# A change to a kernel

A Trainium2 kernel in raw Bass. Each change is traced through the code before it is run; then its result is given, and at the end why.

## The inputs

From the reference program:

~~~python
D_MODEL = 1024
BATCH = 1
SEQ = 512
DEPTH = 2
N_EVEN = (DEPTH + 1) // 2
N_ODD = DEPTH // 2
HEAD_DIM = 64
D_CONV_A = D_MODEL // 2
N_FOX_HEADS = (D_MODEL // 2) // HEAD_DIM
D_FOX = N_FOX_HEADS * HEAD_DIM
SHORT_CONV_WIDTH = 3
CONFORMER_CONV_WIDTH = 31
BLOCK_Q = 128
_FF_RAW = -(-8 * D_MODEL // 3)
D_FF = -(-_FF_RAW // 256) * 256
RMS_EPS = 1e-6
LN_EPS = 1e-5
OFF_GB = 0
OFF_GC = OFF_GB + D_CONV_A
OFF_XA = OFF_GC + D_CONV_A
OFF_Q = OFF_XA + D_CONV_A
OFF_K = OFF_Q + D_FOX
OFF_V = OFF_K + D_FOX
OFF_F = OFF_V + D_FOX
D_IN_EVEN = OFF_F + N_FOX_HEADS
N_A_LAYERS = DEPTH // 2
N_B_LAYERS = DEPTH - N_A_LAYERS
HG_EXPAND = 128
HG_HEADS = D_MODEL // HG_EXPAND
HG_DV = D_MODEL // HG_HEADS
HG_CHUNK = 32
ATT_HEAD_DIM = 64
ATT_Q_HEADS = D_MODEL // ATT_HEAD_DIM
ATT_KV_HEADS = 2
ATT_GROUP = ATT_Q_HEADS // ATT_KV_HEADS
WINDOW = 128
D_FF_2 = 2816
CONV_WIDTH = 3
EPS = 1e-6
F32 = jnp.float32
_drawn_inputs = setup_inputs
def setup_inputs(seed=0):
    out = dict(first_inputs(seed))
    for name, value in second_inputs(seed + 1).items():
        if name != "x":
            out[name + "_2"] = value
    return out
def setup_inputs(seed=0):
    import zlib
    import numpy as np
    out = dict(_drawn_inputs(seed))
    spreads = {}
    factors = {'b_pw1': 4.04,
     'ln_b': 4.315,
     'hg_norm_2': 6.962,
     'hg_lb_logits_2': 8.0,
     'hg_out_norm_2': 8.0,
     'kv_norm_2': 8.0,
     'attn_norm_2': 8.0,
     'attn_sinks_2': 8.0,
     'ffn_norm_2': 5.213,
     'ffn_conv_b_2': 8.0,
     'final_norm_2': 2.837}
    for name, (base, spread) in spreads.items():
        noise = np.random.default_rng([zlib.crc32(name.encode()), seed]).standard_normal(out[name].shape)
        drawn = base * np.exp(spread * noise) if base else spread * noise
        out[name] = __import__('jax').numpy.asarray(drawn.astype(out[name].dtype))
    for name, factor in factors.items():
        out[name] = (out[name] * factor).astype(out[name].dtype)
    return out
~~~

## The kernel

This version passes the check below. Parts that the changes do not touch are left out, as marked.

~~~python
from contextlib import ExitStack
import concourse.bass as bass
from concourse import mybir
F32 = mybir.dt.float32
F32R = mybir.dt.float32r
U32 = mybir.dt.uint32
ALU = mybir.AluOpType
ACT = mybir.ActivationFunctionType
AX_X = mybir.AxisListType.X
P = 128
T = 512
D = 1024
KC = D // P
TT = T // P
FF = 2816
FC = FF // P
FOX_HEADS, FOX_DIM = 8, 64
FOX_HALVES = (((0, (0, 3)), (1, (1, 2))), ((1, (1, 2)), (0, (3,))), ((0, (3,)), (1, (2,))), ((0, (3,)),))
HG_HEADS = 8
SWA_HEADS, SWA_DIM, WINDOW = 16, 64, 128
SHORT_TAPS, LONG_TAPS, FFN_TAPS = 3, 31, 3
RMS_EPS, LN_EPS = 1e-6, 1e-5
LOW_ROW = 32
NEVER = -1e30
LEVELS = (1, 2, 4, 8, 16, 32, 64)
FINE = 6
RING = 4
AHEAD = 3
HALF = FC // 2
PHASES = 4
SHIFTS = 16
CHANNELS = P // SHIFTS
GROUPS = P // CHANNELS
TAPS = SHIFTS - PHASES
STEPS = 3
COLS = T // PHASES
LEAD = 32
LAGS = SHIFTS // PHASES
REACH = COLS + (STEPS - 1) * TAPS // PHASES
LONG = REACH + LAGS - 1
# ... lines 41 to 48 stand in the diff
DVE_SLOTS = 2
HT = T // 2
PAIRS = KC // 2
SLOT_PARTS = (
    ("a_q", 4), ("a_k", 4), ("a_v", 4), ("a_conv", 12), ("a_out", 8), ("a_ffn_in", 2 * FC), ("a_ffn_out", FC),
    ("b_in", 16), ("b_out", 8), ("b_ffn_in", 2 * FC), ("b_ffn_out", FC),
    ("c_fq", 16), ("c_i", 8), ("c_g", 8), ("c_out", 8), ("c_ffn_in", 2 * FC), ("c_ffn_out", FC),
    ("d_kv", 2), ("d_q", 8), ("d_out", 8), ("d_ffn_in", 2 * FC), ("d_ffn_out", FC),
)
def starts(parts):
    at, out = 0, {}
    for name, n in parts:
        out[name] = at
        at += n
    return out, at
SLOT, N_SLOTS = starts(SLOT_PARTS)
VEC_PARTS = (
    ("mix_pre", 16), ("mix_post", 16), ("ffn_pre", 16), ("ffn_post", 16),
    ("w_forget", KC * FOX_HEADS), ("b_forget", 1), ("short_conv", SHORT_TAPS * 4),
    ("b_pw1", 16), ("w_dw", LONG_TAPS * KC), ("b_dw", KC), ("ln_g", KC), ("ln_b", KC), ("b_pw2", KC),
    ("hg_norm", KC), ("lb_logits", 2 * KC), ("hg_out_norm", 1), ("kv_norm", KC), ("attn_norm", KC),
    ("sinks", SWA_HEADS), ("ffn_norm_2", 2 * KC), ("ffn_conv_w", 2 * FFN_TAPS * FC), ("ffn_conv_b", 2 * FC),
    ("final_norm", KC),
)
VEC, N_VEC = starts(VEC_PARTS)
STATS = ("a_pre", "a_post", "a_fpre", "a_fpost", "b_pre", "b_post", "b_fpre", "b_fpost",
         "c_pre", "c_fpre", "d_pre", "d_fpre", "final")
DIRECT = ("c_head",)
# ... lines 77 to 101 left out
def conformer_order():
    items = []
    for c in range(KC):
        items.append(("slot", 2 * c))
        if c > CONV_LAG:
            items.append(("spread", c - CONV_LAG - 1))
        items += [("slot", 2 * c + 1), ("gated", c)]
        if c >= CONV_LAG:
            items.append(("conv", c - CONV_LAG))
    for c in range(KC - CONV_LAG, KC - 1):
        items += [("conv", c), ("spread", c - 1)]
    return items + [("spread", KC - 2), ("conv", KC - 1), ("spread", KC - 1)]
def build(nc, weights, vectors, squares, select_d, masks_d, x_t, out_t):
    with ExitStack() as ctx:
        def sb(name, shape, dt, where=ctx):
            return where.enter_context(nc.sbuf_tensor(name, shape, dt))
# ... lines 118 to 124 left out
        with ExitStack() as landing:
            raw = sb("raw", [P, RING, D], F32, landing)
        w_lo = sb("w_lo", [P, RING, D], F32R)
        w_hi = sb("w_hi", [P, RING, D], F32R)
        sq = sb("sq", [P, 2, T], F32)
        ut = sb("ut", [P, 2, T], F32)
        acc = sb("acc", [P, T], F32)
# ... lines 132 to 135 left out
        ones = sb("ones", [P, P], F32)
        small = sb("small", [P, 64], F32)
        shifted_gain = sb("shifted_gain", [P, KC], F32)
        rs_tok = sb("rs_tok", [P, TT], F32)
        eps = sb("eps", [P, 2], F32)
        with ExitStack() as fox:
            aq = sb("aq", [P, 4, 2, T], F32R, fox)
            ak_hi = sb("ak_hi", [P, 4, 2, T], F32R, fox)
            ak_lo = sb("ak_lo", [P, 4, 2, T], F32R, fox)
            av = sb("av", [P, TT, 512], F32, fox)
            az = sb("az", [P, T + SHORT_TAPS - 1], F32, fox)
            ap = sb("ap", [P, TT, T], F32, fox)
            with ExitStack() as early:
                wf_hi = sb("wf_hi", [P, KC, P // FOX_HEADS, FOX_HEADS], F32R, early)
                wf_lo = sb("wf_lo", [P, KC, P // FOX_HEADS, FOX_HEADS], F32R, early)
            apt = sb("apt", [P, TT, T], F32, fox)
            ac2 = sb("ac2", [P, T], F32R, fox)
            causal = sb("causal", [P, P], F32R, fox)
            ident_r = sb("ident_r", [P, P], F32R, fox)
            select = sb("select", [P, FOX_HEADS], F32R, fox)
            acat_hi = sb("acat_hi", [P, KC, T], F32R, fox)
            acat_lo = sb("acat_lo", [P, KC, T], F32R, fox)
        with ExitStack() as conf:
            by = sb("by", [P, KC, T], F32, conf)
            bshift = sb("bshift", [P, T], F32, conf)
            bsum = sb("bsum", [P, T], F32, conf)
            bmean = sb("bmean", [P, T], F32, conf)
            bvar = sb("bvar", [P, T], F32, conf)
            by_hi = sb("by_hi", [P, KC, T], F32R, conf)
            with ExitStack() as gated:
# ... lines 166 to 177 stand in the diff
                cq = sb("cq", [P, HG_HEADS, T], F32, qk)
                ck = sb("ck", [P, HG_HEADS, T], F32, qk)
            ccat_hi = sb("ccat_hi", [P, KC, T], F32R, hgrn)
            ccat_lo = sb("ccat_lo", [P, KC, T], F32R, hgrn)
            cf = sb("cf", [P, HG_HEADS, T], F32, hgrn)
            cv = sb("cv", [P, TT, D], F32, hgrn)
            cg = sb("cg", [P, KC, T], F32, hgrn)
            ca = sb("ca", [P, 4, T], F32, hgrn)
            ct1 = sb("ct1", [P, 4, T // 2], F32, hgrn)
            ct2 = sb("ct2", [P, 4, T // 4], F32, hgrn)
            rs_head = sb("rs_head", [P, T], F32, hgrn)
            cmask = sb("cmask", [P, len(LEVELS), T // 2], F32, hgrn)
        with ExitStack() as swa:
            dq = sb("dq", [P, 2, 2, T], F32R, swa)
            dk_hi = sb("dk_hi", [P, 2, T], F32R, swa)
            dk_lo = sb("dk_lo", [P, 2, 2, T], F32R, swa)
            dv = sb("dv", [P, TT, P], F32, swa)
            ds_ = sb("ds", [P, 2, TT, 2, 2 * WINDOW], F32, swa)
            dist = sb("dist", [P, 2 * WINDOW], F32, swa)
            dpt = sb("dpt", [P, TT, T], F32, swa)
            dcat_hi = sb("dcat_hi", [P, KC, T], F32R, swa)
            dcat_lo = sb("dcat_lo", [P, KC, T], F32R, swa)
        with ExitStack() as ffn:
            hid_hi = sb("hid_hi", [P, FC, T], F32R, ffn)
            hid_lo = sb("hid_lo", [P, FC, T], F32R, ffn)
            gconv = sb("gconv", [P, 2, T], F32, ffn)
        banks = ctx.enter_context(nc.psum_tensor("bank", [P, 8, T], F32))
        bank = [banks[:, i, :] for i in range(8)]
        STAT, TOK_STAT = bank[4], bank[5]
        agc, ay, ac = sq[:, 0, :], sq[:, 1, :], acc[0:FOX_HEADS, :]
        raw_landed = [sem(f"raw_landed{j}") for j in range(RING)]
        hi_ready, w_ready, slot_done = sem("hi_ready"), sem("w_ready"), sem("slot_done")
# ... lines 210 to 234 left out
        mask_step, y_kept, spread_full = sem("mask_step"), sem("y_kept"), sem("spread_full")
        bz_kept = sem("bz_kept")
        bz4_landed = [sem(f"bz4_landed{j}") for j in range(CONV_RING)]
        shift_full, shift_ready, b_sums, b_squares, mean_full, mean_ready, msq_ready, var_full, var_ready, xc_ready, yn_ready = (
            sem(n) for n in ("shift_full", "shift_ready", "b_sums", "b_squares", "mean_full", "mean_ready", "msq_ready",
                             "var_full", "var_ready", "xc_ready", "yn_ready"))
# ... lines 241 to 283 left out
        def ffn_full(eng, l, n):
# ... lines 285 to 287 left out
            else:
                eng.wait_ge(slot_done, SLOT[f"{l}_ffn_out"] + HALF * (half + 1))
            return bank[4 * (1 - half) + c]
        gated_dram = nc.dram_tensor("gated_dram", (CONV_RING, GROUPS, CHANNELS * PHASES, LONG), F32).ap()
        block = ctx.enter_context(nc.Block())
        @block.sync
        def _(sp):
# ... lines 295 to 308 left out
            sp.dma_start(ap[:, 0, 0:P], squares[:, P:2 * P]).then_inc(consts_landed, 16)
            sp.dma_start(select_raw, select_d).then_inc(consts_landed, 16)
            def loads(a, b):
                with sp.Fori(a // RING, b // RING) as i:
                    for j in range(RING):
                        sp.wait_ge(slot_done, RING * (i - 1) + j + 1)
                        sp.dma_start(raw[:, j, :], weights[bass.ds(RING * i + j, 1)].rearrange("o p n -> p (o n)"))\
                          .then_inc(raw_landed[j], 16)
            def load_next(s):
                sp.wait_ge(slot_done, s - RING + 1)
                load(s, s % RING, s)
            def load_taps():
                sp.wait_ge(taps_zeroed, 1)
                for i in range(SHIFTS):
                    a, r = i // PHASES, i % PHASES
                    k0, k1 = max(0, FIRST - i), min(WINDOW_TAPS, LONG_TAPS + FIRST - i)
                    tap = i + k0 - FIRST
                    of = vectors[:, VEC["w_dw"] + tap * KC:VEC["w_dw"] + (tap + k1 - k0) * KC].rearrange("(g c) n -> c g n", c=CHANNELS)
                    to = bwv[32 * a + r:32 * a + 32:PHASES, :, k0:k1, :].rearrange("c g k n -> c g (k n)")
                    sp.dma_start(to, of).then_inc(taps_landed, 16)
            def shift_gated(c):
                b = c % CONV_RING
                sp.wait_ge(bz_ready, c + 1)
                sp.dma_start(gated_dram[b].rearrange("g (c r) j -> (g c) r j", r=PHASES), bz[:, c % 2, :, :]).then_inc(bz_kept, 16)
                sp.wait_ge(bz_kept, 16 * (c + 1))
                if c >= CONV_RING:
                    sp.wait_ge(conv_full, TILES * (c - CONV_RING + 1))
                for a in range(LAGS):
# ... lines 337 to 346 stand in the diff
                shift_gated(c)
            last = first + RING + 2 * KC
            for s in range(last, last + -last % RING):
                load_next(s)
            loads(last + -last % RING, N_SLOTS - N_SLOTS % RING)
            for n in range(N_SLOTS - N_SLOTS % RING, N_SLOTS):
                load_next(n)
            for c in range(KC):
                if c in POOL_LAST:
                    sp.wait_ge(yp_ready, POOL_LAST.index(c) + 1)
                else:
                    sp.wait_ge(y_ready, DVE_LAST.index(c) + 1)
                sp.dma_start(out_t[:, c, :], m[:, c, :]).then_inc(y_stored, 16)
# ... lines 360 to 366 stand in the diff
                pool.wait_ge(scaled_out, c + 1)
                pool.tensor_tensor(m[:, c, :], m[:, c, :], rs[:, :], ALU.mult).then_inc(yp_ready, 1)
        @block.tensor
        def _(pe):
            def product(out, wh, wl, xh, xl, start, stop):
                pe.matmul(out, wh, xh, start=start, stop=False)
                pe.matmul(out, wh, xl, start=False, stop=False)
                return pe.matmul(out, wl, xh, start=False, stop=stop)
            def weight(part, j, k, n=P):
                return part[:, j, k * n:(k + 1) * n]
            def chunk(s, i, out, xh, xl, ready=None, ks=range(KC)):
                j = s % RING
                pe.wait_ge(w_ready, s + RING * i + 1)
                for k in ks:
                    if ready:
                        ready(k)
                    last = product(out, weight(w_hi, j, k), weight(w_lo, j, k), xh[:, k, :], xl[:, k, :],
                                   k == 0, k == KC - 1)
                if ks[-1] == KC - 1:
                    last.then_inc(slot_done, 1)
            def two_chunks(s, outs, xh, xl, ready, ready_hi=None):
                pe.wait_ge(w_ready, s + 2)
                for k in range(KC):
                    if k == 0 and ready_hi:
                        ready_hi()
                        for w in (w_hi, w_lo):
                            for e in range(2):
                                pe.matmul(outs[e][:, :], weight(w, (s + e) % RING, 0), xh[:, 0, :], start=w is w_hi, stop=False)
                        ready(0)
                        for e in range(2):
                            pe.matmul(outs[e][:, :], weight(w_hi, (s + e) % RING, 0), xl[:, 0, :], start=False, stop=False)
                        continue
                    ready(k)
                    for e in range(2):
                        j = (s + e) % RING
                        last = product(outs[e][:, :], weight(w_hi, j, k), weight(w_lo, j, k), xh[:, k, :], xl[:, k, :],
                                       k == 0, k == KC - 1)
                        if k == KC - 1:
                            last.then_inc(slot_done, 1)
            def token_major(s, banks, first, final, free=None):
                j = s % RING
                pe.wait_ge(w_ready, s + 1)
                for t in range(TT):
                    if free:
                        free(t)
                    for k in range(2):
                        xs = slice(t * P, (t + 1) * P)
                        kk = 2 * first + k
# ... lines 415 to 417 left out
                last.then_inc(slot_done, 1)
            def mean_square(name):
                if name == "final":
                    pe.wait_ge(acc_ready, ACC[name] + KC - 2)
                    pe.matmul(STAT[:, :], ones[:, :], acc[:, :], start=True, stop=False)
                    pe.wait_ge(sq_ready, SQ[name] + KC)
                    pe.matmul(STAT[:, :], ones[:, :], sq[:, (KC - 1) % 2, :], start=False, stop=True).then_inc(sum_full, 1)
                else:
                    pe.wait_ge(acc_ready, ACC[name] + KC - 1)
                    pe.matmul(STAT[:, :], ones[:, :], acc[:, :], start=True, stop=True).then_inc(sum_full, 1)
                if name in TOK:
                    for t in range(TT):
                        last = pe.matmul(TOK_STAT[:, t:t + 1], acc[:, t * P:(t + 1) * P], ones[:, 0:1], start=True, stop=True)
# ... lines 431 to 435 left out
            def half_chunk(s, half, out, xh, xl, ready=None, between=None):
                j = s % RING
# ... lines 438 to 446 left out
            def post_sums(stat, half):
                to = stat_bank(stat, half)[:, tokens(half)]
                pe.wait_ge(acc_ready, ACC[stat] + 3 + 4 * (half + 1))
                pe.matmul(to, ones[:, :], acc[:, tokens(half)], start=True, stop=True).then_inc(sum_full, 1)
            def halved_out(stat, part, xh, xl, ready, ready_hi=None):
# ... lines 452 to 459 left out
                for n in range(4):
                    half_chunk(s + 4 + n, 1, half_bank(stat, 1, n // 2)[:, tokens(n % 2)], xh, xl,
                               between=(lambda: post_sums(stat, 0)) if n == 1 else None).then_inc(slot_done, 1)
            def halved_in(stat, s):
                made, _, _, split = BOUNDARY[stat]
                for half in range(2):
                    for n in range(4):
# ... lines 467 to 471 left out
                        if half:
                            last.then_inc(slot_done, 1)
# ... lines 474 to 486 left out
            def feed_forward(l):
# ... lines 488 to 506 left out
                def back(half, n, i=0, first=False, final=False):
                    s = s1 + HALF * half + n
                    j = s % RING
                    pe.wait_ge(w_ready, s + RING * i + 1)
                    if half == 0:
                        pe.wait_ge(hid_ready, HID[l] + 2 * n + 2 * RING * i + 2)
                    for c in range(4):
                        for kk in range(2):
                            xs = [x[:, 2 * n + kk, :] if isinstance(i, int) else
                                  x[:, bass.ds(2 * RING * i + 2 * n + kk, 1), :].rearrange("p o t -> p (o t)")
                                  for x in (hid_hi, hid_lo)]
                            ws = [w[:, j, 512 * kk + P * c:512 * kk + P * (c + 1)] for w in (w_hi, w_lo)]
                            last = product(bank[4 * (1 - half) + c][:, :], *ws, *xs, first and kk == 0, final and kk == 1)
                        if final and c < 3:
                            last.then_inc(out_full, 1)
                    last.then_inc(slot_done, 1)
                def back_halved(n, halves, between=None):
                    s = s1 + HALF + n
                    j = s % RING
                    pe.wait_ge(w_ready, s + 1)
                    for c in range(4):
                        if between and c == 1:
                            between()
                        for kk in range(2):
                            ws = [w[:, j, 512 * kk + P * c:512 * kk + P * (c + 1)] for w in (w_hi, w_lo)]
                            for half in halves:
                                out = half_bank(f"{l}_fpost", half, c // 2)[:, tokens(c % 2)]
                                xh, xl = (x[:, 2 * n + kk, tokens(half)] for x in (hid_hi, hid_lo))
                                first, final = n == 0 and kk == 0 and c % 2 == 0, n == HALF - 1 and kk == 1
                                pe.matmul(out, ws[0], xh, start=first, stop=False, skip_group_check=True)
# ... lines 537 to 540 left out
                    if 1 in halves:
                        last.then_inc(slot_done, 1)
                for half in range(2):
# ... lines 544 to 553 left out
                    back(half, 0, first=True)
                    with pe.Fori(0, 2) as i:
                        for n in range(1, 1 + RING):
# ... lines 557 to 636 left out
            halved_in("a_fpost", SLOT["b_in"])
            def depthwise(c):
# ... lines 639 to 643 left out
                for i in range(GROUPS // TILES):
                    for q in range(STEPS):
                        at = q * TAPS // PHASES
                        for g in range(TILES):
                            last = pe.matmul(out[32 * g:32 * g + 32, i * COLS:(i + 1) * COLS], bw[:, b, TILES * i + g, q, :],
                                             bz4[:, b, TILES * i + g, at:at + COLS], start=(q == 0), stop=(q == STEPS - 1))
                            if q == STEPS - 1 and i == GROUPS // TILES - 1:
                                last.then_inc(conv_full, 1)
            def spread(c):
                pe.wait_ge(y_kept, c + 1)
                if c == 1:
                    pe.wait_ge(conv_made, 1)
                elif c > 1:
                    pe.wait_ge(xc_ready, c)
                for r in range(PHASES):
                    for i in range(GROUPS // TILES):
                        last = pe.matmul(bank[7][32 * i:32 * i + 32, r * COLS:(r + 1) * COLS], ident[:, PHASES - 1 - r::PHASES],
                                         ut[:, c % 2, i * COLS:(i + 1) * COLS], start=True, stop=True)
                        if r == PHASES - 1:
                            last.then_inc(spread_full, 1)
            for what, n in B_ITEMS:
                if what == "slot" and n >= 4:
                    pe.wait_ge(b_evac, n - 3)
                    chunk(SLOT["b_in"] + n, 0, bank[n % 4][:, :], u_hi, u_lo)
                    if n == 2 * CONV_LAG + 4:
                        pe.wait_ge(conv_made, 1)
                        pe.matmul(STAT[:, :], ones[:, :], by[:, 0, :], start=True, stop=True).then_inc(shift_full, 1)
                elif what == "conv":
                    depthwise(n)
                elif what == "spread":
                    spread(n)
            pe.wait_ge(shift_ready, 1)
# ... lines 676 to 686 stand in the diff
            for n in range(4, 16):
                pe.wait_ge(c_evac, n - 3)
                chunk(SLOT["c_fq"] + n, 0, bank[n % 4][:, :], u_hi, u_lo)
            def value_slot(n):
                def free(t):
                    if n == 0:
                        pe.wait_ge(c_evac, 2 * KC)
                    elif n == 4:
                        pe.wait_ge(i_evac, t + 1)
                token_major(SLOT["c_i"] + n, bank, n % 4, n % 4 == 3, free if n in (0, 4) else None)
            def gate_slot(n):
                if n < 2:
                    pe.wait_ge(co_evac, n + 1)
                else:
                    pe.wait_ge(g_evac, n - 1)
                chunk(SLOT["c_g"] + n, 0, bank[n % 2][:, :], u_hi, u_lo)
            def head_square(hd):
                pe.wait_ge(sq_ready, SQ["c_head"] + hd + 1)
                if hd < 4:
                    pe.wait_ge(co_evac, 4)
                    out = bank[2 + hd % 2]
                else:
                    pe.wait_ge(far_kept, 16)
                    out = bank[hd]
                if hd in (2, 3):
                    pe.wait_ge(rs_ln, RS["c_head"] + hd - 1)
                pe.matmul(out[:, :], ones[:, :], sq[:, hd % 2, :], start=True, stop=True).then_inc(sq_used, 1)
# ... lines 714 to 829 left out
            def window_values(c):
# ... lines 831 to 834 left out
                for n in range(TT):
                    pe.wait_ge(dpt_ready, 4 * c + n + 1)
                    first = 0 if n else 1
                    for kt in range(first, 2):
                        for e in range(2):
                            last = pe.matmul(o[64 * e:64 * e + 64, n * P:(n + 1) * P],
                                             dv[:, n - 1 + kt, 64 * kv:64 * kv + 64],
                                             dpt[:, n, (2 * kt + e) * P:(2 * kt + e + 1) * P],
                                             start=(kt == first), stop=(kt == 1))
# ... lines 844 to 878 left out
        def _(act):
            def log_table():
                act.preload_act_table_set("natural_log_exp_and_others")
            def high_part(s, i=0):
                j = s % RING
                act.wait_ge(raw_landed[j], 16 * i + 16 * (s // RING + 1))
                act.activation(w_hi[:, j, :], raw[:, j, :], ACT.Copy).then_inc(hi_ready, 1)
            def slot_over(s, i=0):
                act.wait_ge(slot_done, s + RING * i + 1)
                if s + AHEAD < N_SLOTS:
                    high_part(s + AHEAD, i)
            def square(name, c, src, bias=0.0):
# ... lines 891 to 895 left out
                act.activation(sq[:, c % 2, :], src, ACT.Square, bias=bias).then_inc(sq_ready, 1)
            def root(name, i=0, src=STAT, scale=1.0 / D, e=0, to=rs):
# ... lines 898 to 917 left out
            def first_slots(s, stat):
                for n in range(3):
                    slot_over(s + n)
# ... lines 921 to 924 left out
            def half_root(stat, half):
                n, t = RS[stat] + half, tokens(half)
                act.wait_ge(sum_full, SUM[stat] + half + 1)
                act.activation(rs[:, t], stat_bank(stat, half)[:, t], ACT.Ln, bias=eps[:, 0:1], scale=1.0 / D).then_inc(rs_ln, 1)
# ... lines 929 to 937 left out
            def keep_pair(stat, half, pair):
# ... lines 939 to 943 left out
                if stat == "b_post":
                    act.activation(sq[:, pair, 0:HT], src[:, 0:HT], ACT.Square, bias=col("b_pw2", n))
                    act.activation(sq[:, pair, HT:T], src[:, HT:T], ACT.Square, bias=col("b_pw2", n + 1)).then_inc(sq_ready, 1)
                else:
                    act.activation(sq[:, pair, :], src[:, :], ACT.Square).then_inc(sq_ready, 1)
# ... lines 949 to 956 left out
            def boundary(stat, last, s):
# ... lines 958 to 963 left out
                if "f" not in stat:
                    act.wait_ge(slot_done, s - 2)
# ... lines 966 to 974 left out
                act.wait_ge(slot_done, s)
# ... lines 976 to 982 left out
                slot_over(s + 1)
                root(split)
                slot_over(s + 2)
            def halved_out(stat, part):
                s = SLOT[part]
                for n in range(4):
                    act.wait_ge(slot_done, s + n + 1)
# ... lines 990 to 993 left out
            def feed_forward(l, second):
                s0, s1 = SLOT[f"{l}_ffn_in"], SLOT[f"{l}_ffn_out"]
                def pair(i, b, over=True):
                    j = 2 * i + b
                    if over:
                        slot_over(s0 + 2 * b, i)
# ... lines 1000 to 1008 left out
                    if over:
                        slot_over(s0 + 2 * b + 1, i)
# ... lines 1011 to 1013 left out
                slot_over(s0 + 3)
# ... lines 1015 to 1019 left out
            def way_back(l, half):
                s = SLOT[f"{l}_ffn_out"] + HALF * half
                with act.Fori(0, 2) as i:
                    for n in range(RING):
                        slot_over(s + n, i)
                for n in range(2 * RING, HALF - 1):
                    slot_over(s + n)
            def last_back(l, half):
                slot_over(SLOT[f"{l}_ffn_out"] + HALF * (half + 1) - 1)
            def halved_ffn_out(l):
# ... lines 1030 to 1034 left out
                for n in range(HALF - 4):
                    slot_over(s + HALF + n)
# ... lines 1037 to 1052 left out
            act.activation(ac2[:, :], ones[:, 0:1].to_broadcast([P, T]), ACT.Copy, scale=0.0).then_inc(zeroed, 1)
            first_slots(0, "a_pre")
            for n in range(8):
                if n >= 3:
                    slot_over(n)
# ... lines 1058 to 1071 left out
            slot_over(SLOT["a_v"])
# ... lines 1073 to 1075 left out
            for n in range(1, 4):
                slot_over(SLOT["a_v"] + n)
# ... lines 1078 to 1082 left out
            for hd in range(FOX_HEADS):
# ... lines 1084 to 1086 left out
                    after(act, pt_full, 4 * hd)
                    act.activation(ap[:, qb, 0:w], bank[4 + qb][:, 0:w], ACT.Exp, bias=nmax[:, i:i + 1],
                                   accum_out=rsum[:, i:i + 1]).then_inc(exp_ready, 1)
                def conv_over(n):
                    slot_over(SLOT["a_conv"] + n)
                    if n % 3 == 2:
                        high_of("a_gate", n // 3, acat_hi[:, n // 3, :])
                slots = range(hd * 12 // 8, (hd + 1) * 12 // 8)
                for n in slots[:-1]:
                    conv_over(n)
                for kt in range(TT):
                    act.wait_ge(pt_full, 4 * hd + kt + 1)
                    after(act, o_ready, 2 * hd)
                    act.activation(apt[:, kt, kt * P:T], bank[4 + kt][:, kt * P:T], ACT.Copy).then_inc(pt_ready, 1)
                conv_over(slots[-1])
                act.wait_ge(o_ready, 2 * hd + 2)
                to = acat_hi[rows_of(hd % 2), 4 + hd // 2, :].rearrange("p (b n) -> p b n", n=P)
                found = bank[3][:, :].rearrange("p (b n) -> p b n", n=P)
                for (_, dst), (r, src) in zip(halves_of(to), halves_of(found)):
                    act.activation(dst, src[r], ACT.Copy).then_inc(oh_ready, 1)
            log_table()
            halved_out("a_post", "a_out")
            feed_forward("a", None)
            halved_ffn_out("a")
            def square_made(c):
                act.wait_ge(xc_ready, c + 1)
                if c >= 2:
# ... lines 1114 to 1124 stand in the diff
                        square_made(KC - 2)
                    act.wait_ge(conv_full, TILES * (n + 1))
                    after(act, spread_full, TILES * (n - 1))
                    act.activation(ut[:, n % 2, :], bank[5 + n % 2][:, :], ACT.Copy).then_inc(y_kept, 1)
                elif what == "spread" and n == 0:
                    act.wait_ge(spread_full, TILES)
                    act.activation(by_phase(by[:, 0, :]), phase_bank(), ACT.Identity, bias=col("b_dw", 0)).then_inc(conv_made, 1)
                elif what == "spread" and n == 1:
                    act.wait_ge(shift_full, 1)
                    act.activation(bshift[:, :], STAT[:, :], ACT.Copy, scale=1.0 / P).then_inc(shift_ready, 1)
                elif what == "spread" and n < KC - 1:
                    square_made(n - 2)
            log_table()
            square_made(KC - 1)
            act.wait_ge(mean_full, 1)
            act.activation(bshift[:, :], STAT[:, :], ACT.Square, scale=1.0 / D).then_inc(msq_ready, 1)
            act.activation(bmean[:, :], STAT[:, :], ACT.Copy, scale=1.0 / D).then_inc(mean_ready, 1)
            act.wait_ge(var_ready, 1)
            root("b_var", src=bvar, scale=1.0, e=1)
            act.preload_act_table_set("silu_and_others")
            for c in range(KC):
                n, v = SPLIT["b_ln"] + c, VALUE["b_ln"] + c
                act.wait_ge(yn_ready, c + 1)
                act.wait_ge(u_ready, n - 1)
                for dst, done in ((by_hi[:, c, :], uh_ready), (ut[:, v % 2, :], ut_ready)):
                    act.activation(dst, by[:, c, :], ACT.Silu, bias=col("ln_b", c), scale=col("ln_g", c)).then_inc(done, 1)
            log_table()
# ... lines 1152 to 1159 left out
            for n in range(16):
                c = n // 2
                if 3 <= n < 15:
                    slot_over(SLOT["c_fq"] + n)
# ... lines 1164 to 1168 left out
            slot_over(SLOT["c_fq"] + 15)
            def value_over(n):
                if n % 4 < 3:
                    slot_over(SLOT["c_i"] + n)
                else:
                    half = slice(512 * (n // 4), 512 * (n // 4) + 512)
                    act.wait_ge(slot_done, SLOT["c_i"] + n + 1)
                    for t in range(TT):
                        act.activation(cv[:, t, half], bank[t][:, :], ACT.Copy, scale=rs_tok[:, t:t + 1]).then_inc(i_evac, 1)
                    slot_over(SLOT["c_i"] + n)
            def gate_over(n):
                slot_over(SLOT["c_g"] + n)
# ... lines 1181 to 1233 left out
            def add_over(l):
                for n in range(KC):
                    slot_over(SLOT[f"{l}_out"] + n)
# ... lines 1237 to 1246 left out
            slot_over(SLOT["d_kv"])
            act.wait_ge(slot_done, SLOT["d_kv"] + 2)
            scaled_input("d_q", "c_ffn")
            slot_over(SLOT["d_kv"] + 1)
# ... lines 1251 to 1272 left out
            slot_over(SLOT["d_q"])
            slot_over(SLOT["d_q"] + 1)
            window_exp(0)
            slot_over(SLOT["d_q"] + 2)
# ... lines 1277 to 1280 left out
            for c in range(KC):
# ... lines 1282 to 1290 left out
                if c + 3 < KC:
                    slot_over(SLOT["d_q"] + c + 3)
# ... lines 1293 to 1305 left out
        def _(dve):
            def low_part(s, i=0):
                j = s % RING
                dve.wait_ge(hi_ready, s + RING * i + 1)
# ... lines 1310 to 1324 left out
            def sum_squares(name, chunks=range(1, KC)):
                for c in chunks:
# ... lines 1327 to 1329 left out
                    dve.tensor_tensor(acc[:, :], sq[:, 0, :] if c == 1 else acc[:, :], sq[:, c % 2, :], ALU.add).then_inc(acc_ready, 1)
# ... lines 1331 to 1334 left out
            def add_pair(stat, half, pair):
                t = tokens(half)
                dve.wait_ge(sq_ready, SQ[stat] + 5 + 2 * half + pair)
                for i in range(2):
                    n = ACC[stat] + 3 + 4 * half + 2 * pair + i
                    dve.wait_ge(acc_ready, n if pair + i else ACC[stat] + 3)
                    dve.tensor_tensor(acc[:, t], acc[:, t], sq[:, pair, tokens(i)], ALU.add).then_inc(acc_ready, 1)
# ... lines 1342 to 1385 left out
            def add_out(l):
                for n in range(KC + 1):
                    if n < KC:
                        dve.wait_ge(slot_done, SLOT[f"{l}_out"] + n + 1)
# ... lines 1390 to 1410 left out
            def feed_forward(l, second):
# ... lines 1412 to 1414 left out
                def pair(i, b):
                    j = 2 * i + b
                    scaled = gconv if second is None else ut
                    dve.wait_ge(slot_done, s0 + 2 * j + 1)
# ... lines 1419 to 1435 left out
                    dve.wait_ge(slot_done, s0 + 2 * j + 2)
# ... lines 1437 to 1454 left out
            def way_back(l, half):
                s = SLOT[f"{l}_ffn_out"] + HALF * half
                with dve.Fori(0, 2) as i:
                    for n in range(RING):
                        low_over(s + n, i)
                for n in range(2 * RING, HALF - 1):
# ... lines 1461 to 1471 left out
            dve.memset(ones[:, :], 1.0).then_inc(consts_made, 1)
# ... lines 1473 to 1496 left out
            for n in range(8):
                dve.wait_ge(slot_done, n + 1)
# ... lines 1499 to 1507 left out
            for e in range(2):
                none = ones[rows_of(1 - e), 0:1].unsqueeze(2).to_broadcast([64, 4, T])
# ... lines 1510 to 1530 left out
            for hd in range(FOX_HEADS):
# ... lines 1532 to 1543 left out
                for n in range(hd * 12 // 8, (hd + 1) * 12 // 8):
                    c, kind = n // 3, n % 3
                    dve.wait_ge(slot_done, SLOT["a_conv"] + n + 1)
# ... lines 1547 to 1598 left out
            def sums(c):
                if c > 1:
                    dve.wait_ge(b_sums, c - 1)
                first = by[:, 0, :] if c == 1 else bsum[:, :]
                dve.tensor_tensor(bsum[:, :], first, by[:, c, :], ALU.add).then_inc(b_sums, 1)
            def squares_of(c):
                dve.wait_ge(sq_ready, SQ["b_var"] + c + 1)
                if c > 1:
                    dve.wait_ge(b_squares, c - 1)
                dve.tensor_tensor(acc[:, :], sq[:, 0, :] if c == 1 else acc[:, :], sq[:, c % 2, :], ALU.add).then_inc(b_squares, 1)
            def shifted(c):
                if c == 0:
                    dve.wait_ge(shift_ready, 1)
                    dve.tensor_tensor(by[:, 0, :], by[:, 0, :], bshift[:, :], ALU.subtract).then_inc(xc_ready, 1)
                    return
                dve.wait_ge(spread_full, TILES * (c + 1))
                dve.scalar_tensor_tensor(out=by_phase(by[:, c, :]), in0=phase_bank(), scalar=col("b_dw", c),
                                         in1=by_phase(bshift[:, :]), op0=ALU.add, op1=ALU.subtract).then_inc(xc_ready, 1)
            def tap_blocks(c):
                b = c % CONV_RING
                if c == 0:
                    dve.wait_ge(taps_landed, 16 * SHIFTS)
                    dve.wait_ge(mask_step, 4 + PHASES)
                if c >= CONV_RING:
                    dve.wait_ge(conv_full, TILES * (c - CONV_RING + 1))
                for q in range(STEPS):
                    full = [P, GROUPS, CHANNELS, PHASES]
                    ins = dve.tensor_tensor(bw[:, b, :, q, :].rearrange("p g (c r) -> p g c r", r=PHASES),
                                            bwv[:, :, TAPS * q:TAPS * q + PHASES, c].unsqueeze(2).to_broadcast(full),
                                            tap_mask[:, :, :].unsqueeze(1).to_broadcast(full), ALU.mult)
                ins.then_inc(bw_ready, 1)
            for what, n in B_ITEMS:
                if what == "slot":
                    dve.wait_ge(slot_done, SLOT["b_in"] + n + 1)
                    after(dve, bz_ready, n // 2 - 1)
# ... lines 1634 to 1641 stand in the diff
                    dve.wait_ge(b_evac, 2 * n + 1)
                    dve.wait_ge(b_sig, n + 1)
                    to = bz[:, n % 2, :, LEAD // PHASES:LEAD // PHASES + COLS].rearrange("p r j -> p j r")
                    value, gate = (ba[:, n % 2, i, :].rearrange("p (j r) -> p j r", r=PHASES) for i in range(2))
                    dve.scalar_tensor_tensor(out=to, in0=value, scalar=col("b_pw1", n), in1=gate, op0=ALU.add, op1=ALU.mult)\
                       .then_inc(bz_ready, 1)
# ... lines 1648 to 1668 stand in the diff
                dve.wait_ge(xc_ready, c + 1)
                dve.tensor_tensor(by[:, c, :], by[:, c, :], bmean[:, :], ALU.subtract).then_inc(xc_ready, 1)
            centred(0)
            centred(1)
            dve.wait_ge(rs_ready, RS["b_var"] + 1)
            for c in range(KC + 2):
                if c < KC:
                    dve.wait_ge(xc_ready, KC + c + 1)
                    dve.tensor_tensor(by[:, c, :], by[:, c, :], rs[:, :], ALU.mult).then_inc(yn_ready, 1)
                if c + 2 < KC:
                    centred(c + 2)
                if c >= 2:
                    low_of("b_ln", c - 2, by_lo[:, c - 2, :], by_hi[:, c - 2, :])
            halved_out("b_post", "b_out")
            feed_forward("b", None)
            halved_ffn_out("b")
            l0, l1, e0, e1 = col("lb_logits", 0, KC), col("lb_logits", KC, KC), small[:, 16:24], small[:, 24:32]
            lb, rest, top = small[:, 0:8], small[:, 8:16], small[:, 32:40]
            dve.tensor_tensor(top, l0, l1, ALU.max).then_inc(lb_step, 1)
            dve.wait_ge(lb_step, 1)
            dve.tensor_tensor(e0, l0, top, ALU.subtract).then_inc(lb_step, 1)
            dve.tensor_tensor(e1, l1, top, ALU.subtract).then_inc(lb_step, 1)
            dve.wait_ge(lb_step, 4)
            dve.tensor_tensor(top, e0, e1, ALU.add).then_inc(lb_step, 1)
            dve.wait_ge(lb_step, 5)
            dve.reciprocal(top, top).then_inc(lb_step, 1)
            dve.wait_ge(lb_step, 6)
# ... lines 1696 to 1700 left out
            for n in range(17):
                if n < 16:
                    c = n // 2
                    dve.wait_ge(slot_done, SLOT["c_fq"] + n + 1)
# ... lines 1705 to 1762 left out
            def gate_evac(n):
                dve.wait_ge(slot_done, SLOT["c_g"] + n + 1)
# ... lines 1765 to 1817 left out
            for e in range(2):
                none = ones[rows_of(1 - e), 0:1].unsqueeze(2).to_broadcast([64, 2, T])
# ... lines 1820 to 1828 left out
            def query_evac(n):
                dve.wait_ge(slot_done, SLOT["d_q"] + n + 1)
# ... lines 1831 to 1917 left out
    before = 0 if lv <= 1 else 2 + 6 * (lv - 2)
    return per_group * g + before + (pair + 1 if lv == 1 else 3 * pair + 2)
def kernel(**inputs):
# ... lines 1921 to 1924 left out
    def feature_slots(w):
        return w.reshape(KC, P, -1, P).transpose(2, 1, 0, 3).reshape(-1, P, D)
    def token_slots(w):
        return w.reshape(4, 2, P, -1, 512).transpose(3, 0, 2, 1, 4).reshape(-1, P, D)
    def woven(*parts):
        return np.stack(parts, 1).reshape(-1, P, D)
    def ffn(w_in, w_out):
        back = w_out.reshape(HALF, 2, P, 2, 512).transpose(3, 0, 2, 1, 4).reshape(-1, P, D)
# ... lines 1933 to 1936 left out
    hg = [w_hg[:, D * i:D * (i + 1)] for i in range(4)]
    slots = [feature_slots(part[3]), feature_slots(part[4]), token_slots(part[5]),
             woven(feature_slots(part[1]), feature_slots(part[2]), feature_slots(part[0])),
             feature_slots(a["w_out"][0]), *ffn(a["w_ffn_in"][0], a["w_ffn_out"][0]),
             woven(feature_slots(w_pw1[:, :D]), feature_slots(w_pw1[:, D:])), feature_slots(a["w_pw2"][0]),
# ... lines 1942 to 1947 left out
    assert weights.shape == (N_SLOTS, P, D)
# ... lines 1949 to 1983 left out
    return np.ascontiguousarray(out.transpose(1, 0, 2).reshape(D, T).T)[None]
~~~

## The check

Each version is built for the chip and then run in the instruction-level simulator with its race detector on. The run must end, and the outputs must be finite and agree with the reference within bounds. A version can fail by a data race, a semaphore race, a deadlock, NaN or inf, wrong values, a read of memory that it has not written, or a refusal by the build. The simulator fills memory that was never written with NaN and refuses most reads of bytes that still belong to an earlier tile.

## Change 1, to the kernel above

~~~diff
--- before.py
+++ after.py
@@ -41,8 +41,9 @@
 FIRST = LEAD - LONG_TAPS + 1 + PHASES - 1
 WINDOW_TAPS = (STEPS - 1) * TAPS + PHASES
 CONV_RING = 3
-CONV_LAG = 3
+CONV_LAG = 2
 TILES = P // 32
+TAPS_AT = 48
 LANDED = 16 * LAGS
 DVE_LAST, POOL_LAST = (0, 1, 3, 4, 6), (2, 5, 7)
 FIRST_TAPS = 3
@@ -166,12 +167,12 @@
                 bz = sb("bz", [P, 2, PHASES, LONG], F32, gated)
                 bz4 = sb("bz4", [P, CONV_RING, GROUPS, REACH], F32, gated)
                 bw = sb("bw", [P, CONV_RING, GROUPS, STEPS, 32], F32, gated)
-                bwv = sb("bwv", [P, GROUPS, WINDOW_TAPS, KC], F32, gated)
                 same = sb("same", [P, LAGS + 1, CHANNELS], F32, gated)
                 shift_of = sb("shift_of", [P, SHIFTS], F32, gated)
                 band = sb("band", [P, PHASES], F32, gated)
                 tap_mask = sb("tap_mask", [P, CHANNELS, PHASES], F32, gated)
                 ba = sb("ba", [P, 2, 2, T], F32, gated)
+                bwv = sb("bwv", [P, GROUPS, WINDOW_TAPS, KC], F32, gated)
             by_lo = sb("by_lo", [P, KC, T], F32R, conf)
         with ExitStack() as hgrn:
             with ExitStack() as qk:
@@ -337,10 +338,11 @@
                     of = gated_dram[b].rearrange("g m j -> m g j")[:, :, a:a + REACH]
                     sp.dma_start(bz4[32 * a:32 * a + 32, b, :, :], of).then_inc(bz4_landed[b], 16)
             first = SLOT["b_in"]
-            loads(RING, first - first % RING)
+            loads(RING, TAPS_AT)
+            load_taps()
+            loads(TAPS_AT, first - first % RING)
             for s in range(first - first % RING, first + RING):
                 load_next(s)
-            load_taps()
             for c in range(KC):
                 for s in (first + RING + 2 * c, first + RING + 2 * c + 1):
                     load_next(s)
@@ -360,7 +362,7 @@
             sp.wait_ge(y_stored, 16 * KC)
         @block.gpsimd
         def _(pool):
-            pool.wait_ge(slot_done, SLOT["b_in"])
+            pool.wait_ge(slot_done, SLOT["a_ffn_in"] + 4)
             pool.memset(bwv[:, :, :, :], 0.0).then_inc(taps_zeroed, 1)
             pool.wait_ge(rs_ready, RS["final"] + 1)
             for c in POOL_LAST:
@@ -676,11 +678,11 @@
             pe.wait_ge(b_sums, KC - 2)
             pe.matmul(STAT[:, :], ones[:, :], bsum[:, :], start=True, stop=False)
             pe.wait_ge(b_squares, KC - 2)
-            pe.matmul(bank[7][:, :], ones[:, :], acc[:, :], start=True, stop=False)
+            pe.matmul(bank[5][:, :], ones[:, :], acc[:, :], start=True, stop=False)
             pe.wait_ge(xc_ready, KC)
             pe.matmul(STAT[:, :], ones[:, :], by[:, KC - 1, :], start=False, stop=True).then_inc(mean_full, 1)
             pe.wait_ge(sq_ready, SQ["b_var"] + KC)
-            pe.matmul(bank[7][:, :], ones[:, :], sq[:, (KC - 1) % 2, :], start=False, stop=True).then_inc(var_full, 1)
+            pe.matmul(bank[5][:, :], ones[:, :], sq[:, (KC - 1) % 2, :], start=False, stop=True).then_inc(var_full, 1)
             halved_out("b_post", "b_out", by_hi, by_lo, normed_input("b_ln"), high_input("b_ln"))
             feed_forward("b")
             halved_in("b_fpost", SLOT["c_fq"])
@@ -1114,11 +1116,13 @@
                     act.wait_ge(b_squares, max(c - 2, 1))
                 act.activation(sq[:, c % 2, :], by[:, c, :], ACT.Square).then_inc(sq_ready, 1)
             for what, n in B_ITEMS:
-                if what == "slot" and n >= 3:
+                if what == "slot" and n % 2 == 0 and n >= 3:
                     slot_over(SLOT["b_in"] + n)
                 elif what == "gated":
                     act.wait_ge(b_evac, 2 * n + 2)
                     act.activation(ba[:, n % 2, 1, :], ba[:, n % 2, 1, :], ACT.Sigmoid, bias=col("b_pw1", KC + n)).then_inc(b_sig, 1)
+                    if n:
+                        slot_over(SLOT["b_in"] + 2 * n + 1)
                 elif what == "conv":
                     if n == KC - 1:
                         square_made(KC - 3)
@@ -1634,8 +1638,8 @@
                     dve.tensor_tensor(ba[:, n // 2 % 2, n % 2, :], bank[n % 4][:, :], rs[:, :], ALU.mult).then_inc(b_evac, 1)
                     if n % 2 == 0 and n:
                         low_over(SLOT["b_in"] + n)
-                    if n % 2 == 0 and n >= 4:
-                        tap_blocks(n // 2 - 2)
+                    if n % 2 == 0 and n:
+                        tap_blocks(n // 2 - 1)
                 elif what == "gated":
                     if n >= 2:
                         dve.wait_ge(bz_kept, 16 * (n - 1))
@@ -1648,21 +1652,21 @@
                     if n:
                         low_over(SLOT["b_in"] + 2 * n + 1)
                     if n == KC - 1:
-                        tap_blocks(KC - 2)
                         tap_blocks(KC - 1)
                 elif what == "spread" and n >= 1:
+                    if n >= 2:
+                        dve.wait_ge(xc_ready, n)
+                        sums(n - 1)
+                    if n >= 3:
+                        squares_of(n - 2)
+                    if n == KC - 1:
+                        squares_of(n - 1)
                     if n == 1:
                         shifted(0)
                     shifted(n)
-                    dve.wait_ge(xc_ready, n)
-                    if n >= 2:
-                        sums(n - 1)
-                    if n >= 3:
-                        squares_of(n - 2)
-            squares_of(KC - 2)
             dve.wait_ge(msq_ready, 1)
             dve.wait_ge(var_full, 1)
-            dve.scalar_tensor_tensor(out=bvar[:, :], in0=bank[7][:, :], scalar=1.0 / D, in1=bshift[:, :],
+            dve.scalar_tensor_tensor(out=bvar[:, :], in0=bank[5][:, :], scalar=1.0 / D, in1=bshift[:, :],
                                      op0=ALU.mult, op1=ALU.subtract).then_inc(var_ready, 1)
             dve.wait_ge(mean_ready, 1)
             def centred(c):
~~~

### Trace

1. Hunks in order.
- `CONV_LAG` 3 to 2, new `TAPS_AT = 48`: item order, and the `n == 2 * CONV_LAG + 4` trigger.
- `bwv` becomes the last buffer in `gated`: addresses of `same`, `shift_of`, `band`, `tap_mask`, `ba`, `bwv`.
- SP: `load_taps()` moves between `loads(RING, TAPS_AT)` and `loads(TAPS_AT, ...)`.
- Pool: memset waits `SLOT["a_ffn_in"] + 4` instead of `SLOT["b_in"]`.
- PE and DVE: variance sums move from bank 7 to bank 5.
- ACT: odd `slot_over` calls move into "gated".
- DVE: `tap_blocks` one chunk earlier; sums and squares go before `shifted(n)`.

2. Addresses, from the common base of fox, conf and ffn. conf: by 16384, four 2048s, by_hi 16384, total 40960. LONG=137, REACH=134, WINDOW_TAPS=28. bz 4384 ends at 45344, bz4 25728 at 71072, bw 18432 at 89504. The small masks (160+64+16+128, plus 16 of alignment) end at 89888, ba at 98080, bwv (16·28·8·4=14336) at 112416. The old total is the same, so space is unchanged.

3. Does the early memset hit live bytes? ffn is 45056+45056+4096=94208, so bwv at 98080 lies above it. In fox, acat_hi ends at 95296 and acat_lo at 111680, so bwv covers acat_lo. Its readers are the a_out matmuls, slots 24 to 31. a_ffn_in is 32, so the memset waits for slot_done 36. The Trainium skill states that matmuls complete in program order, so all a_out reads are over. `pool.wait_ge(slot_done, SLOT["a_ffn_in"] + 4)` closes it.

4. The masks now lie at 89504..89888, inside hid_lo (45056..90112), in its chunk 21. Before, they began at 103840, above ffn. Could they be built while layer a's hid_lo is live? Their writers raise `mask_step` in lines that are left out, ahead of the B_ITEMS loop. If those follow the last a_ffn_out evacuation, the bytes are dead. If earlier, they collide. Nothing printed places them, so this remains a risk and not a finding. ba overlaps gconv and hid_lo, but is written only after `slot_done >= b_in + 1`, when all a_ffn_out matmuls are done.

5. SP. `loads(4, 48)` is Fori(1, 12); its last wait is slot_done 44 and it loads slot 47. Then `taps_zeroed` needs slot_done 36, already passed. Sixteen DMAs fill distinct partition sets (32a+r, step 4), giving taps_landed 256. `loads(48, 96)` is Fori(12, 24), then load_next for 96..101. No slot is skipped or doubled. The taps wait `16 * SHIFTS` in `tap_blocks(0)` is the full count.

6. The order with lag 2: slots 0–3 and gated 0,1; slot4, slot5, gated2, conv0; slot6, spread0, slot7, gated3, conv1; slot8, spread1, slot9, gated4, conv2; and so on to slot14, spread4, slot15, gated7, conv5; then conv6, spread5, spread6, conv7, spread7. The shift matmul now sits at slot 8, after spread0, and waits for `conv_made`, which ACT gives in spread0. ACT's spread1 waits for shift_full, after PE's slot 8. Closed.

7. tap_blocks: slots 2,4,...,14 make chunks 0..6, gated 7 makes 7. Chunk 3 at slot 8 waits conv_full 4 (conv0, already past slot 5 on PE). Chunk 6 at slot 14 waits 16 (conv3, in c=5): the preceding spread2 needs xc_ready 2, from DVE spread1 in c=4. Chunk 7 waits 20 (conv4): spread3 needs xc_ready 3, from DVE spread2 in c=5. No cycle.

8. ACT slot_over order becomes 3 (gated1), 4, 5 (gated2), ..., 14, 15: complete and in order. DVE's `low_over(b_in + 3)` is in its gated1 after b_sig 2, which ACT raises just before over(3). Slots 4 and 5 on PE use weights 102 and 103, prepared by over(1) and over(2) outside this loop, so conv0 does not depend on later ones. over(5) needs raw 106: SP's c=2 trip waits slot_done 103 after `shift_gated(1)`, which needs bz_ready 2 from DVE gated1. Last, over(15) needs raw 116: SP's c=7 trip follows shift_gated(6), with bz_ready 7 and conv_full 16. All earlier.

9. SP ring: `shift_gated(3)` waits conv_full 4 before reusing bz4 slot 0, and shift_gated(7) waits 20. conv4 is in c=6 and its weights were loaded by trip 4. bz stores are waited one by one.

10. DVE spread. n=2: xc_ready 2, `sums(1)`, then shifted(2). n=3: sums(2), squares_of(1), needing sq_ready count 2 from ACT's spread3 (`square_made(1)`, xc 2). n=5: squares_of(3) needs square 3 at ACT spread5, which asks xc 4 and b_squares 1. n=7: sums(6), squares_of(5), squares_of(6). ACT makes squares 5 and 6 in conv7, needing xc_ready 7 (shifted(6)) and b_squares 4 (DVE spread6); both precede DVE's spread7. Totals: b_sums 6, b_squares 6, matching `KC - 2`.
sq reuse: square c waits b_squares c-2, so the reader of that half is past. Each accumulation waits its predecessor, which the Trainium skill requires for a same-engine read after write on VectorE.

11. Could the early acc matmul overwrite a bank still in use? Squares now finish before shifted(7) reads bank 7, so bank 7 would be unsafe, but the sums went to bank 5. Bank 5 last held conv6; conv7 uses bank 6. ACT's copy of conv6 raises y_kept 7, and PE's `pe.wait_ge(y_kept, c + 1)` in spread(6) has already passed it. DVE reads bank 5 after var_full, on which both variance matmuls are complete. b_post's matmuls depend on by_hi, hence rs, hence bvar, so later use of bank 5 follows that read.

12. The removed `wait_ge(xc_ready, n)` after shifted is replaced before sums. bshift is overwritten only after mean_full, which follows xc_ready 8, so shifted(7) is finished. ut reuse: conv n waits spread_full 4(n-1), covering spread n-2. conv7 waits 24, given by spread5, which PE issues earlier.

13. Depthwise's own waits are left out, but bw_ready and bz4 are raised for every chunk in order, as before. Every visible wait is met. The riskiest visible new access is the early memset of bwv over acat_lo, closed by the wait on slot 36. The unplaced mask builds over hid_lo remain the chief doubt; a data race would be the form. The forecast is a pass.

Verdict before the run: it passes the check (chance of passing: 77 in 100).

### Result

The version passed the check. It also gave the right result on a Trainium2 chip.

## Why change 1 passed

A near version failed with a data race:

~~~text
PsumBankConflict: PSUM bank conflict (core 0): DVE READ(bank) and the earlier PE WRITE(bank) both use PSUM bank 7, partitions 0-31, and nothing orders them: the earlier instruction is PE instruction #4102 and engine DVE is only synchronized with PE instructions through #4100.
Prior Instruction I-3973 :  PE Matmult wait:S[b_squares]>=6 out=[dt.float32@bank_set+3584:[[4096, 128], [1, 512]]] in=[dt.float32@acc_set:[[512, 128], [1, 512]], dt.float32@ones_set:[[128, 128], [1, 128]]] start_tensor_calc=True stop_tensor_calc=False tile_size=(128, 128) tile_position=(0, 0) 
[cut]
~~~

From that version to this one:

~~~diff
--- before.py
+++ after.py
@@ -679,9 +679,9 @@
             pe.matmul(STAT[:, :], ones[:, :], bsum[:, :], start=True, stop=False)
             pe.wait_ge(b_squares, KC - 2)
-            pe.matmul(bank[7][:, :], ones[:, :], acc[:, :], start=True, stop=False)
+            pe.matmul(bank[5][:, :], ones[:, :], acc[:, :], start=True, stop=False)
             pe.wait_ge(xc_ready, KC)
             pe.matmul(STAT[:, :], ones[:, :], by[:, KC - 1, :], start=False, stop=True).then_inc(mean_full, 1)
             pe.wait_ge(sq_ready, SQ["b_var"] + KC)
-            pe.matmul(bank[7][:, :], ones[:, :], sq[:, (KC - 1) % 2, :], start=False, stop=True).then_inc(var_full, 1)
+            pe.matmul(bank[5][:, :], ones[:, :], sq[:, (KC - 1) % 2, :], start=False, stop=True).then_inc(var_full, 1)
             halved_out("b_post", "b_out", by_hi, by_lo, normed_input("b_ln"), high_input("b_ln"))
             feed_forward("b")
@@ -1667,5 +1667,5 @@
             dve.wait_ge(msq_ready, 1)
             dve.wait_ge(var_full, 1)
-            dve.scalar_tensor_tensor(out=bvar[:, :], in0=bank[7][:, :], scalar=1.0 / D, in1=bshift[:, :],
+            dve.scalar_tensor_tensor(out=bvar[:, :], in0=bank[5][:, :], scalar=1.0 / D, in1=bshift[:, :],
                                      op0=ALU.mult, op1=ALU.subtract).then_inc(var_ready, 1)
             dve.wait_ge(mean_ready, 1)
~~~

The change moves `squares_of(n - 2)` and, at n = 7, `squares_of(n - 1)` ahead of `shifted(n)`. The sixth `b_squares` therefore comes before `shifted(7)` reads the spread result, and `pe.wait_ge(b_squares, KC - 2)` no longer says that bank 7 is free.

In the near version the next matmul wrote bank 7. The message names PE #4102, the matmul that waits `S[b_squares]>=6`, and a DVE read ordered after PE only through #4100. That read is likely `shifted(7)`, through `phase_bank()`, and #4100 likely the last `spread` matmul; the message does not print the DVE instruction. In the kernel before the change, `squares_of(KC - 2)` stood after the spread loop, behind `shifted(7)` on the VectorE queue, which the Trainium skill calls strict FIFO.

Here the sum goes to `bank[5]`. Its last user, conv 6, was copied out by ACT as `y_kept` 7, and PE waited for that in `spread(6)`. DVE reads `bank[5]` only after `var_full`. The rule, from the Trainium skill and the message, is that two engines may not use one bank and quadrant unordered.

The early memset is also ordered: `SLOT["a_ffn_in"] + 4` is 36, past the `a_out` slots 24 to 31.

The trace in hindsight. The forecast was right. Step 11 decided it: it named the bank 7 hazard, which the near run shows, and closed bank 5 with `y_kept`. Step 3 is false in "bwv covers acat_lo": `bwv` starts at 98080 and `acat_lo` at 95296, so the first 2784 bytes are not covered; the ordering argument stands. Step 10's "square c waits b_squares c-2" does not hold for square 2: the code waits `max(c - 2, 1)`, so square 2 waits 1, which is what protects the half that `squares_of(1)` reads. Step 8's "outside this loop" holds for ACT's calls alone: DVE calls `low_over(SLOT["b_in"] + 2)` at slot 2 of this loop, which is still ahead of conv0, so the conclusion stands. The slot and semaphore numbers agree with the code. Step 4's doubt over the mask writers and step 13's over the waits in `depthwise` rested on left-out lines; the pass shows the checker found no fault there. The chip gave the right result, though that one run proves no order.

To carry over. When a reduction step is moved ahead of the read of a PSUM bank, check whether its semaphore was also what released that bank to the next matmul, and then find which wait releases the bank now written.
